# A change to a kernel

A Trainium2 kernel in raw Bass. Each change is traced through the code before it is run; then its result is given, and at the end why.

## The inputs

From the reference program:

~~~python
D_MODEL = 1024
BATCH = 1
SEQ = 2048
DEPTH = 1
DEC_BATCH = 1
DEC_SEQ = 32
PAST_LEN = 512
CHUNK = 64
MIX_WIDTH = D_MODEL
POOL_WIDTH = MIX_WIDTH // 2
POOL_WINDOWS = (2, 4, 8, 16)
POOL_GROUPS = len(POOL_WINDOWS)
POOL_GROUP_WIDTH = POOL_WIDTH // POOL_GROUPS
POOL_HIST = max(POOL_WINDOWS) - 1
SB_WIDTH = MIX_WIDTH - POOL_WIDTH
SB_HEAD_DIM = 64
SB_HEADS = SB_WIDTH // SB_HEAD_DIM
SB_SCALE = 1.0 / math.sqrt(SB_HEAD_DIM)
QBLOCK = 128
D_FF = int(math.ceil(8 * D_MODEL / 3 / 256)) * 256
DEEPNORM_ALPHA = (2 * DEPTH) ** 0.25
DEEPNORM_BETA = (8 * DEPTH) ** -0.25
LN_EPS = 1e-5
kernel_name = "pool_stickbreak_hybrid_stream_step"
_drawn_inputs = setup_inputs
def setup_inputs(seed: int = 0) -> dict:
    key = jax.random.key(seed)
    kk = jax.random.split(key, 20)
    f32 = jnp.float32
    nrm = lambda k, shape: jax.random.normal(k, shape, f32)
    v_col = jnp.concatenate([jnp.ones((POOL_WIDTH + 2 * SB_WIDTH,), f32),
                             jnp.full((SB_WIDTH,), DEEPNORM_BETA, f32)])
    return {
        "x_prompt": nrm(kk[0], (BATCH, SEQ, D_MODEL)),
        "x_sample": nrm(kk[1], (DEC_BATCH, DEC_SEQ, D_MODEL)),
        "cache_k": nrm(kk[2], (DEPTH, DEC_BATCH, PAST_LEN, SB_HEADS, SB_HEAD_DIM)),
        "cache_v": DEEPNORM_BETA * nrm(kk[3], (DEPTH, DEC_BATCH, PAST_LEN, SB_HEADS, SB_HEAD_DIM)),
        "state_pool": nrm(kk[4], (DEPTH, DEC_BATCH, POOL_HIST, POOL_WIDTH)),
        "c_prompt": nrm(kk[5], (BATCH, D_MODEL)),
        "c_sample": nrm(kk[6], (DEC_BATCH, D_MODEL)),
        "w_ada": 0.5 * D_MODEL ** -0.5 * nrm(kk[7], (DEPTH, D_MODEL, 6 * D_MODEL)),
        "b_ada": 0.02 * nrm(kk[8], (DEPTH, 6 * D_MODEL)),
        "w_in": D_MODEL ** -0.5 * nrm(kk[9], (DEPTH, D_MODEL, POOL_WIDTH + 3 * SB_WIDTH)) * v_col,
        "w_pool": POOL_GROUP_WIDTH ** -0.5 * nrm(kk[10], (DEPTH, POOL_GROUPS, POOL_GROUP_WIDTH, POOL_GROUP_WIDTH)),
        "pool_scale": 1.0 + 0.1 * nrm(kk[11], (DEPTH, POOL_WIDTH)),
        "w_o": DEEPNORM_BETA * MIX_WIDTH ** -0.5 * nrm(kk[12], (DEPTH, MIX_WIDTH, D_MODEL)),
        "ln1_g": 1.0 + 0.02 * nrm(kk[13], (DEPTH, D_MODEL)),
        "ln1_b": 0.02 * nrm(kk[14], (DEPTH, D_MODEL)),
        "w_gu": D_MODEL ** -0.5 * nrm(kk[15], (DEPTH, D_MODEL, 2 * D_FF)),
        "w_down": DEEPNORM_BETA * D_FF ** -0.5 * nrm(kk[16], (DEPTH, D_FF, D_MODEL)),
        "ln2_g": 1.0 + 0.02 * nrm(kk[17], (DEPTH, D_MODEL)),
        "ln2_b": 0.02 * nrm(kk[18], (DEPTH, D_MODEL)),
    }
def setup_inputs(seed=0):
    import zlib
    import numpy as np
    out = dict(_drawn_inputs(seed))
    spreads = {}
    factors = {'cache_k': 8.0,
     'cache_v': 7.297,
     'state_pool': 4.718,
     'pool_scale': 5.304,
     'ln1_g': 20.531,
     'ln1_b': 21.55,
     'ln2_g': 23.292,
     'ln2_b': 23.719,
     'w_gu': 3.612,
     'w_down': 3.615}
    for name, (base, spread) in spreads.items():
        noise = np.random.default_rng([zlib.crc32(name.encode()), seed]).standard_normal(out[name].shape)
        drawn = base * np.exp(spread * noise) if base else spread * noise
        out[name] = __import__('jax').numpy.asarray(drawn.astype(out[name].dtype))
    for name, factor in factors.items():
        out[name] = (out[name] * factor).astype(out[name].dtype)
    return out
~~~

## The kernel

This version passes the check below. Parts that the changes do not touch are left out, as marked.

~~~python
import concourse.bass as bass
from concourse import mybir
from contextlib import ExitStack
f32 = mybir.dt.float32
f16 = mybir.dt.float16
bf16 = mybir.dt.bfloat16
i32 = mybir.dt.int32
ALU = mybir.AluOpType
ACT = mybir.ActivationFunctionType
AX = mybir.AxisListType
RMAX = bass.bass_isa.ReduceOp.max
P = 128
D = 1024
KD = D // P
SEQ = 2048
NT = SEQ // P
# ... lines 17 to 26 left out
NF = FF // P
# ... lines 28 to 35 left out
def encoder_step(nc, x_prompt, x_sample, cache_k, cache_v, state_pool, c_prompt, c_sample,
# ... lines 37 to 41 left out
    with ctx:
        def sb(name, shape, dt):
            return ctx.enter_context(nc.sbuf_tensor(name, shape, dt))
        def sem(name):
            return ctx.enter_context(nc.semaphore(name))
# ... lines 47 to 52 left out
        gs_dram = nc.dram_tensor("gs_dram", (NF, P, 7, 2, 512), f16).ap()
# ... lines 54 to 68 left out
        def w32(at, n):
            assert at + n <= WORK, (at, n)
            return work[:, at:at + n]
# ... lines 72 to 75 left out
        C_SGU, C_SWD, C_SWO, C_SMIX = 5, 6, 7, 8
# ... lines 77 to 89 left out
        def c1(i, n=1):
            return col[:, i:i + n]
# ... lines 92 to 145 left out
        D_R = [w32(8192, 1024), w32(9216, 1024)]
        D_X1 = [w32(10240, 1024), w32(11264, 1024)]
        D_XH = [w32(12288, 1024), w32(13312, 1024)]
        D_HF = [w32(14352, 1024), w32(15376, 1024)]
        D_STAT = [w32(22544, 16), w32(22560, 16)]
        E_HID = w16(0, NF * 2 * 768).rearrange("p (j h t) -> p j h t", j=NF, h=2)
        E_X1 = [w32(16896 + 1024 * i, 1024) for i in range(3)]
# ... lines 153 to 161 stand in the diff
        E_SIG2 = w32(32944, 384)
        E_SUM = [w32(22576 + 384 * i, 384) for i in range(3)]
        E_DHL = [w16(at, 2048).rearrange("p (h n) -> p h n", h=2)
                 for at in (24624, 25648, 26672, 27696, 22576, 23600)]
        E_DRAW = [w32(28720 + 1024 * i, 1024) for i in range(3)] + [w32(22576, 1024), w32(23600, 1024)]
        E_TMP = w32(31792, 1024)
        E_SIG, E_T = w32(31792, 384), w32(32176, 384)
# ... lines 169 to 207 left out
            sem("ck_mm"), sem("ck_set"), sem("sz_mm"), sem("ssig"), sem("sprod"), sem("sat_mm"),
            sem("sat_set"), sem("so_mm"), sem("so_split"))
        gate_mm, gate_set = sem("gate_mm"), sem("gate_set")
        wo_raw = sem("wo_raw")
        wo_hi, wo_lo = sem("wo_hi"), sem("wo_lo")
        dx_in = [sem("dx_in0"), sem("dx_in1")]
        d_mm, d_mo, d_res, d_aggr1, d_rstd1 = sem("d_mm"), sem("d_mo"), sem("d_res"), sem("d_aggr1"), sem("d_rstd1")
        d_x1, d_aggr2, d_rstd2, d_xhat = sem("d_x1"), sem("d_aggr2"), sem("d_rstd2"), sem("d_xhat")
        x1_stored = [sem("x1_stored0"), sem("x1_stored1")]
        d_tr, d_full, d_hi, d_lo = sem("d_tr"), sem("d_full"), sem("d_hi"), sem("d_lo")
        gu_raw, gu_hi, gu_lo = sem("gu_raw"), sem("gu_hi"), sem("gu_lo")
        gu_mm, sig_set, hid_set, hid_hi, hid_lo = sem("gu_mm"), sem("sig_set"), sem("hid_set"), sem("hid_hi"), sem("hid_lo")
        wd_raw = [sem(f"wd_raw{i}") for i in range(3)]
        wd_hi, wd_lo, dn_mm = sem("wd_hi"), sem("wd_lo"), sem("dn_mm")
        t_sum, tok_sum, c_set, add_set = sem("t_sum"), sem("tok_sum"), sem("c_set"), sem("add_set")
        gs_stored, gs_in = sem("gs_stored"), [sem("gs_in0"), sem("gs_in1")]
        e_x1, y_stored = [sem(f"e_x1_{i}") for i in range(3)], [sem(f"y_stored{i}") for i in range(3)]
        e_mo, e_res, e_aggr, e_rstd, e_y = sem("e_mo"), sem("e_res"), sem("e_aggr"), sem("e_rstd"), sem("e_y")
        class Steps:
            def __init__(self, eng, sem_):
                self.eng, self.sem, self.n, self.reg, self.lo, self.per = eng, sem_, 0, None, 0, 0
# ... lines 229 to 243 left out
        def tile_cols(t):
            return slice(t * P, t * P + P) if t < NT else slice(SEQ, TOK)
# ... lines 246 to 268 left out
        def hid_n(grp, j, blk):
            return HID_AT[grp] + len(E_BLKS[grp]) * j + blk + 1
        def blk_width(grp, blk):
            return E_BLKS[grp][blk][1]
        def blk_cols(grp, blk):
            return E_BLKS[grp][blk][0] - E_BLKS[grp][0][0]
        LN2_TILES = [*range(14), NT, *range(14, NT)]
# ... lines 276 to 282 stand in the diff
        GS_MM = {key: at + 1 for at, key in enumerate(GS_STEPS)}
        def product_n(grp, q, j):
            return MM_AT[grp - 1] + GS_MM[q, j]
        def copy_n(grp, c, j):
            return 3 * NF * (grp - 1) + 3 * j + c
        def add_n(grp, a, j):
            return 2 * NF * (grp - 1) + 2 * j + a
# ... lines 290 to 316 left out
        w_gu_c = w_gu[0].rearrange("(k p) (w j n) -> j w p k n", p=P, w=2, n=P)
# ... lines 318 to 332 left out
        def _(sp):
# ... lines 334 to 338 left out
            def load_x(t):
                if t >= 8:
                    sp.wait_ge(a_tr, 8 * (t // 4 - 1))
                if t < NT:
# ... lines 343 to 365 left out
            for t in range(8, NT + 1, 2):
# ... lines 367 to 517 left out
            sp.dma_start(D_LN1[0], ln1_g[0:1, :].partition_broadcast(P)).then_inc(ln_in, 16)
            sp.wait_ge(wo_lo, KD)
            sp.dma_start(D_LN1[1], ln1_b[0:1, :].partition_broadcast(P)).then_inc(ln_in, 16)
            sp.wait_ge(av_mm, NTILE)
            sp.dma_start(D_X[1], xp_t[1]).then_inc(dx_in[1], 16)
            sp.dma_start(C_QS, q_s_dram.rearrange("h p t -> p h t")).then_inc(smp_in, 16)
            sp.dma_start(C_KS, k_s_dram.rearrange("h p t -> p h t")).then_inc(smp_in, 16)
            sp.dma_start(C_VN[0:TS, :], nv_s).then_inc(smp_in, 16)
# ... lines 526 to 535 stand in the diff
                sp.wait_ge(d_x1, t + 1)
                sp.dma_start(x1_t[t], D_X1[s]).then_inc(x1_stored[s], 16)
            for t in range(14):
                step_d(t, t % 2)
# ... lines 540 to 548 stand in the diff
            for t in (14, 15):
                sp.wait_ge(d_x1, t + 1)
                sp.dma_start(x1_t[t], D_X1[t % 2]).then_inc(x1_stored[t % 2], 16)
            sp.wait_ge(d_x1, 17)
# ... lines 553 to 571 stand in the diff
            def x1_in(n):
                tile = LN2_TILES[n]
                if n >= 3:
                    sp.wait_ge(y_stored[n % 3], 16 * (n // 3))
                if tile == NT:
                    sp.dma_start(E_X1[n % 3][0:TS, :], x1_dram[SEQ:TOK, :]).then_inc(e_x1[n % 3], 16)
                else:
                    sp.dma_start(E_X1[n % 3], x1_t[tile]).then_inc(e_x1[n % 3], 16)
            def y_out(n):
                tile = LN2_TILES[n]
                sp.wait_ge(e_y, n + 1)
                if tile == NT:
                    sp.dma_start(y_sample[0], E_X1[n % 3][0:TS, :]).then_inc(y_stored[n % 3], 16)
                else:
                    sp.dma_start(yp_t[tile], E_X1[n % 3]).then_inc(y_stored[n % 3], 16)
            for grp in range(3):
# ... lines 588 to 608 stand in the diff
                    if j in (15, 17, 19) and (15, 17, 19).index(j) < len(second):
# ... lines 610 to 616 stand in the diff
                    load_gs(0, 2, 5)
                    load_gs(0, 5, 7)
                    sp.wait_ge(wd_lo, g0 + 2 * NF)
                    load_gs(1, 0, 2)
                    load_gs(1, 2, 5)
                    load_gs(1, 5, 7)
            for n in (15, 16):
                y_out(n)
            for s in range(3):
                sp.wait_ge(y_stored[s], 16 * ((NT - s) // 3 + 1))
        @block.gpsimd
        def _(pool):
# ... lines 629 to 653 left out
            for t in range(NT + 1):
# ... lines 655 to 679 left out
            def head_split(blk, issued):
# ... lines 681 to 689 left out
                pool.tensor_tensor(dst[1], st, dst[0], ALU.subtract).then_inc(o_split, 1)
# ... lines 691 to 697 left out
                    head_split(blk, min(m + 1, NTILE))
                    blk += 1
            def rstd_d(ready, done, n, s):
                pool.wait_ge(ready, n)
                rstd(D_STAT[s]).then_inc(done, 1)
            def lo_d(t, s, rows=P):
                pool.wait_ge(d_hi, t + 1)
# ... lines 705 to 735 stand in the diff
                cols, n = blk_cols(grp, blk), blk_width(grp, blk)
                pool.wait_ge(hid_hi, hid_n(grp, j, blk))
                pool.tensor_tensor(E_HID[:, j, 1, cols:cols + n], E_H[:, 0:n], E_HID[:, j, 0, cols:cols + n],
                                   ALU.subtract).then_inc(hid_lo, 1)
            def lo_half(grp, j, half):
                cols, n = half_cols(grp, half), half_width(grp)
                full = (E_C2, E_C3)[half][:, 0:n]
                pool.wait_ge(hid_hi, half_n(grp, half, j))
                pool.tensor_tensor(E_HID[:, j, 1, cols:cols + n], full, E_HID[:, j, 0, cols:cols + n],
                                   ALU.subtract).then_inc(hid_lo, 1)
# ... lines 746 to 748 left out
            def token_sums(grp):
# ... lines 750 to 756 left out
                def split(q, k, full):
# ... lines 758 to 761 left out
                    return pool.tensor_tensor(lo, full, hi, ALU.subtract)
                pool.wait_ge(gu_mm, MM_AT[grp - 1])
                pool.wait_ge(wd_lo, 2 * NF * (grp - 1) + 2)
                for k in range(4):
# ... lines 766 to 770 left out
                    pool_step(x, s2, x, ALU.subtract)
                    own.done(split(3, k, x))
                    pool_step(s2, s1, s2, ALU.subtract)
                    own.done(split(2, k, s2))
                    pool_step(s1, part(4 + k, 0, 0), part(4 + k, 0, 1), ALU.add)
                    pool_step(s1, s1, s2, ALU.subtract)
                    own.done(split(4, k, s1))
                    own.wait()
                pool.memset(c1(C_SPARE), 0.0).then_inc(tok_sum, 1)
# ... lines 780 to 790 stand in the diff
                            rstd_e(6 * grp - 3 + j)
                        lo_half(grp, j, 1)
                        lo_half(grp, j, 0)
                if grp < 2:
                    token_sums(grp + 1)
                for n, slot in PASSES[2 * grp]:
                    rstd_e(n)
# ... lines 798 to 800 left out
        def _(act):
            act.wait_ge(ct_mm, 1)
            act.activation(A_CSIG, ps[:, 6, 0:16], ACT.Sigmoid).then_inc(ssig, 1)
            def modulate(src_bank, full, t, s, vec, group, done, rows=P):
                for k in range(KD):
                    ins = act.activation(full[:, k * P:k * P + rows],
                                         ps[:, src_bank + k // 4, (k % 4) * P:(k % 4) * P + rows], ACT.Identity,
# ... lines 808 to 810 left out
            def hi_part(t, full, full_done, hi_done, rows=P):
                act.wait_ge(full_done, t + 1)
                act.activation(hidden_t[:, :, 0, tile_cols(t)], full.rearrange("p (k t) -> p k t", k=KD)[:, :, 0:rows],
                               ACT.Identity).then_inc(hi_done, 1)
            def full_a(g, k):
# ... lines 816 to 819 left out
                act.activation(A_FULL[:, k // 2, k % 2, :], ps[:, 4 + k % 4, :], ACT.Identity,
                               scale=mod_t[:, 1, k, 0:1], bias=mod_t[:, 0, k, 0:1]).then_inc(a_full, 1)
            def high_a(g, q):
                act.wait_ge(a_full, 8 * g + 2 * q + 2)
                act.activation(hidden_t[:, 2 * q:2 * q + 2, 0, BLK * g:BLK * (g + 1)], A_FULL[:, q, :, :],
                               ACT.Identity).then_inc(a_hi, 1)
# ... lines 826 to 832 left out
            def sample_a():
                act.wait_ge(a_tr, 33)
                for k in range(KD):
                    ins = act.activation(A_SFULL[:, k, :], ps[:, 4, TS * k:TS * (k + 1)], ACT.Identity,
# ... lines 837 to 839 left out
                act.activation(hidden_t[:, :, 0, SEQ:TOK], A_SFULL, ACT.Identity).then_inc(a_hi, 1)
            act.wait_ge(mod_set, 1)
            def w_split(c, s):
                act.wait_ge(w_s, c + 1)
                act.activation(B_HL[s][:, 0:KD * P], B_RAW[s], ACT.Identity,
                               scale=c1(C_W + 2 * s)).then_inc(w_hi, 1)
            def evac_pool(c, s):
                for blk in range(5):
                    act.wait_ge(proj_mm, 5 * c + blk + 1)
                    n = PB if blk < 4 else PB - TS
                    if blk == 4:
                        act.activation(B_U[:, 2080:2080 + TS], ps[:, 4, n:PB], ACT.Identity, scale=c1(C_W + 2 * s + 1))
                    act.activation(B_U[:, 16 + PB * blk:16 + PB * blk + n], ps[:, blk, 0:n], ACT.Identity,
                                   scale=c1(C_W + 2 * s + 1)).then_inc(proj_out, 1)
            def evac(c, s, dst, blk):
                act.wait_ge(proj_mm, 5 * c + blk + 1)
                act.activation(dst[:, PB * blk:PB * (blk + 1)], ps[:, blk, 0:PB], ACT.Identity,
                               scale=c1(C_W + 2 * s + 1)).then_inc(proj_out, 1)
            def wpool_evac(g):
                for blk in range(5):
# ... lines 860 to 862 left out
                    act.activation(B_S[g % 2][:, BLK * blk:BLK * blk + n], ps[:, 5 + m % 2, 0:n], ACT.Identity,
# ... lines 864 to 878 left out
            def high_part(c, src):
                act.wait_ge(proj_out, 5 * c + 5)
                act.activation(B_THL[c % 2][:, 0, :], src[:, 0:SEQ], ACT.Identity,
# ... lines 882 to 891 left out
            def rows_out(m):
# ... lines 893 to 896 left out
                act.activation(B_STG[m % 4][0:rows, 0:n], ps[0:rows, 5 + m % 2, 0:n], ACT.Identity).then_inc(kvt_out, 1)
            for c in range(8, 16):
# ... lines 899 to 902 left out
                elif c > 9:
# ... lines 904 to 906 left out
                elif 12 <= c < 14:
                    act.wait_ge(k_stored[s], 64)
                elif c >= 14:
# ... lines 910 to 928 left out
            def plus(m):
# ... lines 930 to 934 left out
                elif u == 2 and j == 0:
# ... lines 936 to 939 left out
                if j == 0 and u in ADA_AT:
# ... lines 941 to 943 left out
                    act.activation(MOD_ROW, ps[:, 0, 256:512], ACT.Identity).then_inc(mod_new, 1)
# ... lines 945 to 950 left out
            def at_copy(k):
# ... lines 952 to 958 left out
                act.activation(C_AT[k % 4][:, j0:BLK], ps[:, 4 + k % 2, j0:BLK], ACT.Identity,
                               scale=c1(C_SMIX)).then_inc(at_act, 1)
            def head_low(blk, k):
# ... lines 962 to 964 left out
                act.activation(C_OLOW[0:HD, :], ps[HD:P, 6 + blk % 2, :], ACT.Identity).then_inc(o_low, 1)
            def pool_high(g, q):
# ... lines 967 to 971 left out
                act.activation(hidden_t[:, g, 0, at], C_POOL[:, at], ACT.Identity, scale=c1(C_SMIX)).then_inc(pool_hi, 1)
            def wo_high(k):
# ... lines 974 to 977 left out
                act.activation(D_WO[k][:, 0, :], D_RAW[k], ACT.Identity, scale=c1(C_SWO)).then_inc(wo_hi, 1)
# ... lines 979 to 1001 left out
                for dst, sc in ((C_SP[g], -SCALE), (C_SA[g], SCALE)):
                    act.activation(dst[:, 0:PAST], ps[:, 6, 0:PAST], ACT.Sigmoid, scale=sc).then_inc(ssig, 1)
                    act.activation(dst[:, PAST:PAST + TS], ps[:, 7, 0:TS], ACT.Sigmoid, scale=sc).then_inc(ssig, 1)
            def tile_d(t, s, first=False, rows=P, group=0):
                act.wait_ge(d_tr, t + 1)
                if not first:
                    act.wait_ge(d_lo, t - 1)
                modulate(4, D_HF[s], t, s, 3, group, d_full, rows)
                hi_part(t, D_HF[s], d_full, d_hi, rows)
            def gu_split(n, s, used):
# ... lines 1012 to 1026 stand in the diff
                act.wait_ge(gu_mm, m)
                if m > 1:
                    act.wait_ge(hid_set, m - 1)
                if grp and j == 0 and blk == 0:
                    act.wait_ge(e_res, 6 * grp)
                act.activation(E_SIG[:, 0:n], ps[:, 2 * blk, 0:n], ACT.Sigmoid, scale=c1(C_F1)).then_inc(sig_set, 1)
                act.wait_ge(hid_set, m)
                act.activation(E_HID[:, j, 0, cols:cols + n], E_H[:, 0:n], ACT.Identity).then_inc(hid_hi, 1)
            def copy1(grp, j):
                n = half_width(grp)
                act.wait_ge(gu_mm, product_n(grp, 1, j))
                if j >= 2:
                    act.wait_ge(hid_set, half_n(grp, 0, j - 2))
                elif j == 1:
                    act.wait_ge(e_res, 6 * grp)
                act.activation(E_C1[j % 2][:, 0:n], ps[:, 3 * (j % 2), 0:n], ACT.Identity).then_inc(c_set, 1)
            def copy2(grp, j):
                n = half_width(grp)
                act.wait_ge(gu_mm, product_n(grp, 6, j))
                if j:
                    act.wait_ge(hid_lo, half_n(grp, 0, j - 1))
                act.activation(E_C2[:, 0:n], ps[:, 3 * (j % 2), 0:n], ACT.Identity).then_inc(c_set, 1)
            def copy3(grp, j):
                n = half_width(grp)
                act.wait_ge(gu_mm, product_n(grp, 7, j))
                if j:
                    act.wait_ge(hid_lo, half_n(grp, 1, j - 1))
                act.activation(E_C3[:, 0:n], ps[:, 3 * (j % 2), 0:n], ACT.Identity).then_inc(c_set, 1)
# ... lines 1055 to 1062 left out
            def sigmoid2(grp, j):
                n = half_width(grp)
                act.wait_ge(gu_mm, product_n(grp, 4, j))
                act.wait_ge(add_set, add_n(grp, 2, j))
                act.activation(E_SIG2[:, 0:n], ps[:, 3 * (j % 2), 0:n], ACT.Sigmoid, scale=c1(C_F1)).then_inc(sig_set, 1)
            def high_half(grp, j, half):
                n, cols = half_width(grp), half_cols(grp, half)
                act.wait_ge(hid_set, half_n(grp, half, j))
                act.activation(E_HID[:, j, 0, cols:cols + n], (E_C2, E_C3)[half][:, 0:n],
                               ACT.Identity).then_inc(hid_hi, 1)
            def load_dn(g):
                if g >= 3:
                    act.wait_ge(wd_lo, g - 2)
                j = g % NF
                act.dma_start(draw_home(g), w_down[0, P * j:P * (j + 1), :]).then_inc(wd_raw[g % 3], 16)
            def dn_split(g):
                act.wait_ge(wd_raw[g % 3], 16 * (g // 3 + 1))
                act.activation(E_DHL[slab_home(g)][:, 0, :], draw_home(g), ACT.Identity,
                               scale=c1(C_SWD)).then_inc(wd_hi, 1)
                if 2 <= g % (2 * NF) < 2 * NF - 2:
                    load_dn(g + 2)
            def gate_rows(b):
                act.wait_ge(gate_mm, b + 3)
                act.activation(E_G2[:, b, :], ps[:, 4 + 2 * b:6 + 2 * b, :].rearrange("p a n -> p (a n)"),
                               ACT.Identity).then_inc(gate_set, 1)
            for t in range(15):
                if t == 14:
                    act.wait_ge(so_mm, 2)
                    act.activation(E_TMP, ps[:, 6:8, :].rearrange("p a n -> p (a n)"), ACT.Identity).then_inc(parts_copied, 1)
# ... lines 1092 to 1103 stand in the diff
            def rest_of_slabs(g0):
                load_dn(g0 + 3)
                for g in range(g0 + 2, g0 + 2 * NF):
                    if g0 + 4 <= g < g0 + 2 * NF - 2:
                        act.wait_ge(dn_mm, slab_used(g - 4))
                    elif g == g0 + 2 * NF - 2 and g0 < 4 * NF:
# ... lines 1110 to 1144 stand in the diff
                g0 = 2 * NF * grp
                copy1(grp, 0)
                for j in range(NF):
                    if j:
                        high_half(grp, j - 1, 0)
                    if j == NF - 2:
                        load_dn(g0)
                        load_dn(g0 + 1)
                    sigmoid1(grp, j)
                    copy2(grp, j)
                    if j == NF - 1:
                        act.wait_ge(gu_mm, product_n(grp, 3, NF - 2))
# ... lines 1157 to 1160 left out
                    else:
                        load_dn(g0 + 2)
# ... lines 1163 to 1165 left out
                act.wait_ge(gu_mm, MM_AT[grp])
                rest_of_slabs(g0)
        @block.vector
        def _(v):
# ... lines 1170 to 1190 left out
            def xhat_a(t, rows=P):
                x, stat = A_X[t % 8][0:rows, :], A_STAT[t % 8][0:rows, :]
                v.wait_ge(a_rstd, t + 1)
                v.tensor_scalar(x, x, stat[:, 12:13], stat[:, 15:16], ALU.subtract, ALU.mult).then_inc(a_xhat, 1)
            def low_a(g, q):
                v.wait_ge(a_hi, 4 * g + q + 1)
                hi, lo = [hidden_t[:, 2 * q:2 * q + 2, half, BLK * g:BLK * (g + 1)] for half in range(2)]
                v.tensor_tensor(lo, A_FULL[:, q, :, :], hi, ALU.subtract).then_inc(a_lo, 1)
# ... lines 1199 to 1261 left out
            def prep_scale(c):
# ... lines 1263 to 1269 left out
                if 8 <= c < 12:
                    pair = c - 8
                    step(v.tensor_tensor(small[:, 83:84], c1(C_TF + pair), c1(C_TF + 4 + pair), ALU.mult))
                    for i, sign in enumerate((-SCALE, SCALE)):
                        own.done(v.tensor_scalar(c1(C_Z + 2 * pair + i), small[:, 83:84], sign, None, ALU.mult))
                v.tensor_tensor(c1(C_W + 2 * s + 1), c1(C_W + 2 * s + 1), c1(C_FH), ALU.mult).then_inc(w_s, 1)
            def prep_low(c):
                s = c % 2
                v.wait_ge(w_hi, c + 1)
                v.scalar_tensor_tensor(B_HL[s][:, KD * P:2 * KD * P], B_RAW[s], c1(C_W + 2 * s),
                                       B_HL[s][:, 0:KD * P], ALU.mult, ALU.subtract).then_inc(w_lo, 1)
            def pool_rows(g):
# ... lines 1282 to 1294 left out
                own.done(v.scalar_tensor_tensor(dst[:, first:UW], src[:, first:UW], 1.0 / win,
                                                B_U[:, first:UW], ALU.mult, ALU.subtract))
                step(v.tensor_tensor(dst[:, 16:first], src[:, 16:first], c1(C_INV, win - 1), ALU.mult))
                v.tensor_tensor(dst[:, 16:first], dst[:, 16:first], B_U[:, 16:first],
                                ALU.subtract).then_inc(pooled_set, 1)
# ... lines 1300 to 1306 left out
            def low_part(c, src):
                v.wait_ge(t_hi, c - 3)
                v.scalar_tensor_tensor(B_THL[c % 2][:, 1, :], src[:, 0:SEQ], c1(C_TS + c - 4), B_THL[c % 2][:, 0, :],
                                       ALU.mult, ALU.subtract).then_inc(t_lo, 1)
# ... lines 1311 to 1331 left out
            for g in range(4):
                for q in range(4):
                    t = 4 * g + 8 + q
                    if t <= NT:
                        stats_a(t, P if t < NT else TS)
# ... lines 1337 to 1339 left out
                    if t <= NT and (q == 3 or t == NT):
                        xhat_a(t, P if t < NT else TS)
            v.wait_ge(a_hi, 17)
            v.tensor_tensor(hidden_t[:, :, 1, SEQ:TOK], A_SFULL, hidden_t[:, :, 0, SEQ:TOK],
                            ALU.subtract).then_inc(a_lo, 1)
# ... lines 1345 to 1432 left out
            def pool_low(g, q):
# ... lines 1434 to 1438 left out
                v.scalar_tensor_tensor(hidden_t[:, g, 1, at], C_POOL[:, at], c1(C_SMIX), hidden_t[:, g, 0, at],
                                       ALU.mult, ALU.subtract).then_inc(pool_lo, 1)
            def wo_low(k):
                v.wait_ge(wo_hi, k + 1)
                v.scalar_tensor_tensor(D_WO[k][:, 1, :], D_RAW[k], c1(C_SWO), D_WO[k][:, 0, :],
                                       ALU.mult, ALU.subtract).then_inc(wo_lo, 1)
# ... lines 1445 to 1450 left out
            def fin_scales():
# ... lines 1452 to 1454 left out
                pow2(top[:, 0:3], c1(C_SGU, 3), c1(C_FGU, 3), 3)
# ... lines 1456 to 1506 left out
            def sample_out():
# ... lines 1508 to 1511 left out
                v.tensor_tensor(hidden_t[:, 4:8, 1, SEQ:TOK], st, hidden_t[:, 4:8, 0, SEQ:TOK],
                                ALU.subtract).then_inc(so_split, 1)
# ... lines 1514 to 1520 left out
            def front_d(t):
                s, rows, group = t % 2, P if t < NT else TS, t // NT
                r, bank0 = slice(0, rows), 2 * s if t < NT else 6
                v.wait_ge(d_mm, t + 1)
# ... lines 1525 to 1532 left out
            def xhat_d(t):
                s, r = t % 2, slice(0, P if t < NT else TS)
# ... lines 1535 to 1537 left out
                v.tensor_scalar(D_XH[s][r, :], D_X1[s][r, :], D_STAT[s][r, 12:13], D_STAT[s][r, 15:16],
                                ALU.subtract, ALU.mult).then_inc(d_xhat, 1)
            def back_d(t):
                s, rows = t % 2, P if t < NT else TS
# ... lines 1542 to 1544 left out
                    v.wait_ge(ln_in, 64)
                step(v.scalar_tensor_tensor(D_R[s][r, :], D_R[s][r, :], stat[r, 12:13], D_LN1[0][r, :],
                                            ALU.subtract, ALU.mult))
                if t >= 2:
                    v.wait_ge(x1_stored[s], 16 * (t // 2))
                    v.wait_ge(d_xhat, t - 1)
                v.scalar_tensor_tensor(D_X1[s][r, :], D_R[s][r, :], stat[r, 15:16], D_LN1[1][r, :],
                                       ALU.mult, ALU.add).then_inc(d_x1, 1)
# ... lines 1553 to 1566 stand in the diff
            for t in range(NT + 1):
                front_d(t)
                if t:
                    xhat_d(t - 1)
                back_d(t)
                if t in (0, 1):
                    keys_turned(2 * t)
                    keys_turned(2 * t + 1)
                if t in (3, 4):
                    sample_weights(t - 3)
                if t in (5, 6):
                    sample_turned(t - 5)
                if t == 7:
                    sample_out()
# ... lines 1581 to 1590 stand in the diff
                gate = ps[:, 2 * blk, 0:n]
                up = ps[:, 2 * blk + 1, 0:n]
                v.wait_ge(sig_set, m)
                step(v.scalar_tensor_tensor(E_T[:, 0:n], gate, c1(C_F1), E_SIG[:, 0:n], ALU.mult, ALU.mult))
                if m > 1:
                    v.wait_ge(hid_lo, m - 1)
                v.scalar_tensor_tensor(E_H[:, 0:n], up, c1(C_F2), E_T[:, 0:n],
                                       ALU.mult, ALU.mult).then_inc(hid_set, 1)
            def gate1(grp, j):
                n = half_width(grp)
                v.wait_ge(gu_mm, product_n(grp, 2, j))
# ... lines 1602 to 1609 left out
            def up2(grp, j):
                n = half_width(grp)
                v.wait_ge(gu_mm, product_n(grp, 5, j))
# ... lines 1613 to 1623 left out
            def hidden1(grp, j):
                n = half_width(grp)
                v.wait_ge(gu_mm, product_n(grp, 3, j))
# ... lines 1627 to 1630 left out
            def dn_low(g):
                v.wait_ge(wd_hi, g + 1)
                home = E_DHL[slab_home(g)]
                v.scalar_tensor_tensor(home[:, 1, :], draw_home(g), c1(C_SWD), home[:, 0, :],
                                       ALU.mult, ALU.subtract).then_inc(wd_lo, 1)
            SLOT_OF = dict(pair for tiles in PASSES for pair in tiles)
            def rows_of(n):
                return slice(0, TS if LN2_TILES[n] == NT else P)
            def summed(n):
                r, bank0 = rows_of(n), 2 * SLOT_OF[n]
                group = 1 if LN2_TILES[n] == NT else 0
                if LN2_TILES[n] == NT:
# ... lines 1643 to 1661 left out
            def normed(n):
                r = rows_of(n)
                x, stat = E_X1[n % 3][r, :], E_STAT[n % 3][r, :]
                v.wait_ge(e_rstd, n + 1)
                step(v.scalar_tensor_tensor(x, x, stat[:, 12:13], ln2_rows[r, 0, :], ALU.subtract, ALU.mult))
                v.scalar_tensor_tensor(x, x, stat[:, 15:16], ln2_rows[r, 1, :],
                                       ALU.mult, ALU.add).then_inc(e_y, 1)
            v.wait_ge(ln_in, 64)
            for grp in range(3):
# ... lines 1671 to 1687 stand in the diff
                            own.wait()
                        continue
                    gate1(grp, j)
                    gated1(grp, j)
                    if j < 3:
                        counted(6 * grp - 3 + j)
                    if j == NF - 1:
# ... lines 1695 to 1704 left out
                for j in range(NF):
                    dn_low(g0 + NF + j)
                    if j == 2:
                        for n in first:
                            if LN2_TILES[n] == NT:
# ... lines 1710 to 1724 left out
        def _(pe):
# ... lines 1726 to 1822 left out
            def turn_sample():
                pe.wait_ge(a_xhat, NT + 1)
# ... lines 1825 to 1900 left out
            def first_mix(k):
# ... lines 1902 to 1911 left out
                if k == KD - 1:
                    mm.then_inc(d_mm, 1)
# ... lines 1914 to 1989 left out
            def mix_out(t, s):
# ... lines 1991 to 2000 left out
                mm.then_inc(d_mm, 1)
# ... lines 2002 to 2022 left out
            for t in range(2, NT + 1):
                if t < NT:
# ... lines 2025 to 2038 left out
                    pe.wait_ge(so_split, 1)
                    gate_turn(1, 6)
            pe.wait_ge(parts_copied, 1)
            fold_sample(6, d_mm)
            bank_free = [(d_mo, NT - 1), (d_mo, NT), None, None]
            def free_banks(slot, after):
                pe.wait_ge(*bank_free[slot])
# ... lines 2046 to 2053 stand in the diff
                        for k in range(KD):
                            for wh, xh in TERMS:
                                mm = pe.matmul(ps[:, 2 * blk + w, 0:width], E_GHL[s][:, wh, w, k, :],
                                               hidden_t[:, k, xh, at:at + width],
                                               start=(k == 0 and (wh, xh) == (0, 0)),
                                               stop=(k == KD - 1 and (wh, xh) == TERMS[-1]))
                    mm.then_inc(gu_mm, 1)
                    if grp == 0 and j == 0:
                        turn(15 + blk, 1 - blk, D_XH, d_xhat, d_tr, 4, d_full, P if blk == 0 else TS)
            def product(grp, q, j):
# ... lines 2064 to 2069 left out
                elif q == 2 and j >= 2:
                    pe.wait_ge(add_set, add_n(grp, 1, j - 2))
                elif q == 5 and j >= 2:
                    pe.wait_ge(hid_set, half_n(grp, 0, j - 2))
                elif q in (6, 7, 4):
                    pe.wait_ge(c_set, copy_n(grp, {6: 1, 7: 2, 4: 3}[q], j))
                elif q == 3:
# ... lines 2077 to 2089 left out
                mm.then_inc(gu_mm, 1)
            def gate_turn2(b):
                pe.wait_ge(d_full, NT + 1)
                pe.wait_ge(d_mo, NT + 1)
# ... lines 2094 to 2098 left out
            def down(p):
                grp = p // 2
                nb = len(E_BLKS[grp])
                for j, i in down_steps(p):
                    n, slot = PASSES[p][i]
                    g, tile = NF * p + j, LN2_TILES[n]
                    rows = TS if tile == NT else P
# ... lines 2106 to 2114 left out
                    for half in range(2):
                        for term, (wh, xh) in enumerate(TERMS):
                            m = 3 * j + term
                            if tile == NT:
# ... lines 2119 to 2128 left out
            for grp in range(3):
# ... lines 2130 to 2132 left out
                elif grp == 1:
                    pe.wait_ge(d_hi, NT + 1)
                    pe.wait_ge(d_lo, NT + 1)
# ... lines 2136 to 2169 left out
~~~

## The check

Each version is built for the chip and then run in the instruction-level simulator with its race detector on. The run must end, and the outputs must be finite and agree with the reference within bounds. A version can fail by a data race, a semaphore race, a deadlock, NaN or inf, wrong values, a read of memory that it has not written, or a refusal by the build. The simulator fills memory that was never written with NaN and refuses most reads of bytes that still belong to an earlier tile.

## Change 1, to the kernel above

~~~diff
--- before.py
+++ after.py
@@ -153,9 +153,9 @@
         E_G2 = w32(19968, 2048).rearrange("p (b n) -> p b n", b=2)
         E_H = w32(22016, 384)
         E_STAT = [w32(22400 + 16 * i, 16) for i in range(3)]
-        E_GRAW = w32(22576, 2048)
+        E_GRAW = [w32(22576, 2048), w32(16896, 2048)]
         E_GHL = [w16(24624 + 2048 * s, 4096).rearrange("p (h w k n) -> p h w k n", h=2, w=2, k=KD) for s in range(2)]
-        E_TSUM = [w32(30768, 512), w32(31280, 512)]
+        E_TSUM = [w32(at, 512) for at in (30768, 31280, 18944, 19456)]
         E_THL = w16(28720, 4096).rearrange("p (q h n) -> p q h n", q=4, h=2)
         E_GS = [w16(24624 + 3584 * s, 7168).rearrange("p (q h k n) -> p q h k n", q=7, h=2, k=4) for s in range(2)]
         E_C1, E_C2, E_C3 = [w32(22016, 384), w32(31792, 384)], w32(32176, 384), w32(32560, 384)
@@ -276,7 +276,15 @@
         PASSES = [((0, 3), (1, 0), (2, 1)), ((3, 2), (4, 3), (5, 1)), ((6, 3), (7, 0), (8, 1)),
                   ((9, 2), (10, 3), (11, 1)), ((12, 3), (13, 0), (14, 1)), ((15, 2), (16, 3))]
         GS_AT = {1: 0, 2: 1, 6: 2, 5: 3, 7: 4, 4: 5, 3: 6}
-        T_AT = (1, 0, 3, 2)
+        T_AT = (1, 0, 2, 3)
+        def graw_home(m):
+            return E_GRAW[0 if m == 0 or m % 2 else 1]
+        def std_n(n):
+            return 5 * n - 3 if n else 1
+        def sum_n(m, i):
+            return (5 * m - 2 if m < NF else 5 * NF - 3) + i
+        def stored_n(m):
+            return 48 + 64 * m if m < NF else 64 * NF
         GS_STEPS = [(1, 0)] + [(q, j + (q == 1)) for j in range(NF) for q in (2, 6, 5, 7, 1, 4, 3)
                                if (q, j) != (1, NF - 1)]
         MM_AT = (2 * NF, 9 * NF, 16 * NF)
@@ -526,10 +534,10 @@
             sp.dma_start(C_CV, cache_v[0, 0].rearrange("(i p) h d -> p i (h d)", p=P)).then_inc(smp_in, 16)
             def load_dx(t, s):
                 sp.dma_start(D_X[s], xp_t[t]).then_inc(dx_in[s], 16)
-            def load_gu(c):
+            def load_gu(m):
                 for w in range(2):
-                    sp.dma_start(E_GRAW[:, 1024 * w:1024 * (w + 1)].rearrange("p (k n) -> p k n", k=KD),
-                                 w_gu_c[c, w]).then_inc(gu_raw, 16)
+                    sp.dma_start(graw_home(m)[:, 1024 * w:1024 * (w + 1)].rearrange("p (k n) -> p k n", k=KD),
+                                 w_gu_c[m % NF, w]).then_inc(gu_raw, 16)
             def step_d(t, s):
                 sp.wait_ge(d_res, t + 1)
                 load_dx(t + 2, s)
@@ -540,9 +548,8 @@
                 if t == 8:
                     sp.wait_ge(so_split, 1)
                     load_gu(0)
-                if t == 13:
+                if t == 12:
                     sp.wait_ge(gu_lo, 1)
-                    sp.wait_ge(t_sum, 4)
                     load_gu(1)
             sp.wait_ge(d_res, 15)
             sp.dma_start(D_X[0][0:TS, :], x_sample[0]).then_inc(dx_in[0], 16)
@@ -553,19 +560,25 @@
             sp.dma_start(x1_dram[SEQ:TOK, :], D_X1[0][0:TS, :]).then_inc(x1_stored[0], 16)
             sp.wait_ge(x1_stored[0], 9 * 16)
             sp.wait_ge(x1_stored[1], 8 * 16)
-            def next_gu(c):
-                sp.wait_ge(gu_lo, 5 * c - 4)
-                sp.wait_ge(t_sum, 4 * c)
-                load_gu(c)
-            def store_gs(n):
+            def next_gu(m):
+                if m == 2:
+                    sp.wait_ge(d_mm, NT + 1)
+                    sp.wait_ge(d_x1, NT + 1)
+                else:
+                    sp.wait_ge(gu_lo, std_n(m - 2))
+                    sp.wait_ge(t_sum, 4 * (m - 2))
+                load_gu(m)
+            def store_blocks(n):
                 half = E_GHL[n % 2].rearrange("p h w k n -> p h (w k n)")
-                sp.wait_ge(gu_lo, 5 * n + 5)
-                if n:
-                    sp.wait_ge(gs_stored, 64 * n)
                 sp.dma_start(gs_dram[n, :, 0], half[:, :, 0:512]).then_inc(gs_stored, 16)
                 sp.dma_start(gs_dram[n, :, 1], half[:, :, 512:1024]).then_inc(gs_stored, 16)
                 sp.dma_start(gs_dram[n, :, 6], half[:, :, 1536:2048]).then_inc(gs_stored, 16)
-                sp.dma_start(gs_dram[n, :, 2:6], E_THL).then_inc(gs_stored, 16)
+            def store_gs(m):
+                sp.wait_ge(gu_lo, sum_n(m, 3))
+                sp.wait_ge(gs_stored, stored_n(m - 1))
+                if m < NF:
+                    store_blocks(m)
+                sp.dma_start(gs_dram[m % NF, :, 2:6], E_THL).then_inc(gs_stored, 16)
             def load_gs(j, first, last):
                 sp.dma_start(E_GS[j % 2][:, first:last].rearrange("p q h k n -> p q h (k n)"),
                              gs_dram[j, :, first:last]).then_inc(gs_in[j % 2], 16)
@@ -588,21 +601,24 @@
                 n0, g0 = 6 * grp, 2 * NF * grp
                 for c in range(NF):
                     if grp == 0:
-                        store_gs(c)
-                        if c + 2 < NF:
+                        if c == 0:
+                            store_blocks(0)
+                        if c + 2 <= NF:
                             next_gu(c + 2)
+                        store_gs(c + 1)
                     elif c + 2 < NF:
                         for q, first, last in ((2, 0, 2), (7, 2, 5), (3, 5, 7)):
                             sp.wait_ge(gu_mm, product_n(grp, q, c))
                             load_gs(c + 2, first, last)
                     if grp and 3 <= c < 6:
                         y_out(n0 - 3 + c - 3)
-                    if 8 <= c < 11:
-                        if grp == 0 and c == 8:
-                            sp.wait_ge(d_x1, NT + 1)
-                            sp.wait_ge(gu_mm, 1)
+                    if grp and 8 <= c < 11:
                         x1_in(n0 + c - 8)
                 first, second = PASSES[2 * grp], PASSES[2 * grp + 1]
+                if grp == 0:
+                    sp.wait_ge(gu_mm, 2 * NF)
+                    for n in range(3):
+                        x1_in(n)
                 for j in range(NF):
                     if j in (8, 10, 13):
                         y_out(first[(8, 10, 13).index(j)][0])
@@ -610,7 +626,7 @@
                         x1_in(second[(15, 17, 19).index(j)][0])
                 if grp < 2:
                     if grp == 0:
-                        sp.wait_ge(gs_stored, 64 * NF)
+                        sp.wait_ge(gs_stored, stored_n(NF))
                     sp.wait_ge(dn_mm, slab_used(g0 + 2 * NF - 4))
                     load_gs(0, 0, 2)
                     sp.wait_ge(dn_mm, slab_used(g0 + 2 * NF - 3))
@@ -705,31 +721,24 @@
                 pool.tensor_tensor(hidden_t[:, :, 1, tile_cols(t)],
                                    D_HF[s].rearrange("p (k t) -> p k t", k=KD)[:, :, 0:rows],
                                    hidden_t[:, :, 0, tile_cols(t)], ALU.subtract).then_inc(d_lo, 1)
-            def weight_sums(n, pair):
-                b11, b21, b12, b22 = [E_GRAW[:, 512 * i:512 * (i + 1)] for i in range(4)]
+            def weight_sums(m, pair):
+                b11, b21, b12, b22 = [graw_home(m)[:, 512 * i:512 * (i + 1)] for i in range(4)]
                 if pair == 0:
-                    pool.wait_ge(gu_raw, 32 * (n + 1))
-                    if n:
-                        pool.wait_ge(gu_lo, 5 * n)
+                    pool.wait_ge(gu_raw, 32 * (m + 1))
+                    if m > 1:
+                        pool.wait_ge(gu_lo, sum_n(m - 1, 3))
                     pool.tensor_tensor(E_TSUM[0], b12, b11, ALU.subtract).then_inc(t_sum, 1)
-                    pool.wait_ge(t_sum, 4 * n + 1)
+                    pool.wait_ge(t_sum, 4 * m - 3)
                     pool.tensor_tensor(E_TSUM[1], b22, E_TSUM[0], ALU.subtract).then_inc(t_sum, 1)
                 else:
-                    pool.wait_ge(t_sum, 4 * n + 2)
-                    pool.wait_ge(gu_lo, 5 * n + 2)
-                    pool.tensor_tensor(E_TSUM[0], b21, E_TSUM[1], ALU.subtract).then_inc(t_sum, 1)
-                    pool.wait_ge(t_sum, 4 * n + 3)
-                    pool.wait_ge(gu_lo, 5 * n + 3)
-                    pool.tensor_tensor(E_TSUM[1], b22, b12, ALU.subtract).then_inc(t_sum, 1)
+                    pool.tensor_tensor(E_TSUM[2], b22, b12, ALU.subtract).then_inc(t_sum, 1)
+                    pool.wait_ge(t_sum, 4 * m - 2)
+                    pool.tensor_tensor(E_TSUM[3], b21, E_TSUM[1], ALU.subtract).then_inc(t_sum, 1)
             for t in range(NT + 1):
                 rstd_d(d_aggr1, d_rstd1, t + 1, t % 2)
                 if t >= 2:
                     lo_d(t - 2, t % 2)
                 rstd_d(d_aggr2, d_rstd2, t + 1, t % 2)
-                if t == 12:
-                    weight_sums(0, 0)
-                if t == 14:
-                    weight_sums(0, 1)
             lo_d(15, 1)
             lo_d(16, 0, TS)
             def lo_hid(grp, j, blk):
@@ -780,11 +789,9 @@
             for grp in range(3):
                 for j in range(NF):
                     if grp == 0:
-                        if j + 1 < NF:
-                            weight_sums(j + 1, 0)
+                        weight_sums(j + 1, 0)
                         lo_hid(grp, j, 0)
-                        if j + 1 < NF:
-                            weight_sums(j + 1, 1)
+                        weight_sums(j + 1, 1)
                         lo_hid(grp, j, 1)
                     else:
                         if j < 3:
@@ -1012,15 +1019,15 @@
                 act.wait_ge(gu_raw, 32 * (n + 1))
                 if used is not None:
                     act.wait_ge(gu_mm, used)
-                    act.wait_ge(gs_stored, 64 * (n - 1))
-                act.activation(E_GHL[s][:, 0, :, :, :].rearrange("p w k n -> p (w k n)"), E_GRAW, ACT.Identity,
+                    act.wait_ge(gs_stored, stored_n(n - 2))
+                act.activation(E_GHL[s][:, 0, :, :, :].rearrange("p w k n -> p (w k n)"), graw_home(n), ACT.Identity,
                                scale=c1(C_SGU)).then_inc(gu_hi, 1)
-            def sum_split(n, pair):
+            def sum_split(m, pair):
                 for i in range(2 * pair, 2 * pair + 2):
-                    act.wait_ge(t_sum, 4 * n + i + 1)
-                    if n and i == 0:
-                        act.wait_ge(gs_stored, 64 * n)
-                    act.activation(E_THL[:, T_AT[i], 0, :], E_TSUM[i % 2], ACT.Identity,
+                    act.wait_ge(t_sum, 4 * m - 3 + i)
+                    if m > 1 and i == 0:
+                        act.wait_ge(gs_stored, stored_n(m - 1))
+                    act.activation(E_THL[:, T_AT[i], 0, :], E_TSUM[i], ACT.Identity,
                                    scale=c1(C_SGU)).then_inc(gu_hi, 1)
             def hidden(grp, j, blk):
                 m, n, cols = hid_n(grp, j, blk), blk_width(grp, blk), blk_cols(grp, blk)
@@ -1092,12 +1099,8 @@
                 tile_d(t, t % 2, t < 2)
                 if t in (1, 2):
                     sample_sigmoids(t - 1)
-                if t == 9:
-                    gu_split(0, 0, None)
-                if t == 13:
-                    sum_split(0, 0)
-                if t == 14:
-                    sum_split(0, 1)
+                if t in (9, 12):
+                    gu_split(t // 3 - 3, t // 3 - 3, None)
             def first_slabs(g0):
                 dn_split(g0)
                 dn_split(g0 + 1)
@@ -1110,35 +1113,33 @@
                         act.wait_ge(tok_sum, g0 // (2 * NF) + 1)
                     dn_split(g)
             for j in range(NF):
-                if j + 1 < NF:
-                    gu_split(j + 1, (j + 1) % 2, 2 * j if j else None)
+                if j == 0:
+                    tile_d(15, 1, False, P, 0)
+                elif j + 1 < NF:
+                    gu_split(j + 1, (j + 1) % 2, 2 * j)
                 else:
-                    act.wait_ge(gu_lo, 5 * NF - 4)
-                    act.wait_ge(t_sum, 4 * NF)
+                    act.wait_ge(gu_lo, std_n(NF - 1))
+                    act.wait_ge(t_sum, 4 * (NF - 1))
                     load_dn(0)
                     load_dn(1)
-                if j == 0:
-                    tile_d(15, 1, False, P, 0)
                 hidden(0, j, 0)
                 if j == 0:
                     tile_d(16, 0, False, TS, 1)
-                if j + 1 < NF:
-                    sum_split(j + 1, 0)
-                else:
+                sum_split(j + 1, 0)
+                if j + 1 == NF:
                     act.wait_ge(gu_mm, 2 * NF - 2)
-                    act.wait_ge(gs_stored, 64 * (NF - 1))
+                    act.wait_ge(gs_stored, stored_n(NF - 2))
                     first_slabs(0)
-                    act.wait_ge(gs_stored, 64 * NF)
-                    load_dn(2)
                 hidden(0, j, 1)
-                if j + 1 < NF:
-                    sum_split(j + 1, 1)
+                sum_split(j + 1, 1)
                 if j == 0:
                     act.wait_ge(x1_stored[0], 144)
                     act.wait_ge(x1_stored[1], 128)
                     act.wait_ge(d_x1, NT + 1)
                 if j in (1, 2):
                     gate_rows(j - 1)
+            act.wait_ge(gs_stored, stored_n(NF))
+            load_dn(2)
             act.wait_ge(gu_mm, MM_AT[0])
             rest_of_slabs(0)
             for grp in (1, 2):
@@ -1553,14 +1554,14 @@
                 v.wait_ge(d_x1, t + 1)
                 stats(D_X1[s], stat, rows, d_aggr2)
             def gu_low(n, s):
-                v.wait_ge(gu_hi, 5 * n + 1)
-                v.scalar_tensor_tensor(E_GHL[s][:, 1, :, :, :].rearrange("p w k n -> p (w k n)"), E_GRAW, c1(C_SGU),
+                v.wait_ge(gu_hi, std_n(n))
+                v.scalar_tensor_tensor(E_GHL[s][:, 1, :, :, :].rearrange("p w k n -> p (w k n)"), graw_home(n), c1(C_SGU),
                                        E_GHL[s][:, 0, :, :, :].rearrange("p w k n -> p (w k n)"),
                                        ALU.mult, ALU.subtract).then_inc(gu_lo, 1)
-            def sum_low(n, pair):
+            def sum_low(m, pair):
                 for i in range(2 * pair, 2 * pair + 2):
-                    v.wait_ge(gu_hi, 5 * n + i + 2)
-                    v.scalar_tensor_tensor(E_THL[:, T_AT[i], 1, :], E_TSUM[i % 2], c1(C_SGU), E_THL[:, T_AT[i], 0, :],
+                    v.wait_ge(gu_hi, sum_n(m, i))
+                    v.scalar_tensor_tensor(E_THL[:, T_AT[i], 1, :], E_TSUM[i], c1(C_SGU), E_THL[:, T_AT[i], 0, :],
                                            ALU.mult, ALU.subtract).then_inc(gu_lo, 1)
             gate_rows(0, 4)
             v.wait_ge(gate_set, 1)
@@ -1581,10 +1582,8 @@
                 if t == 9:
                     gate_rows(1, 6)
                     v.wait_ge(gate_set, 2)
-                if t == 11:
-                    gu_low(0, 0)
-                if t in (14, 15):
-                    sum_low(0, t - 14)
+                if t in (12, 15):
+                    gu_low(t // 3 - 4, t // 3 - 4)
             xhat_d(NT)
             def hidden(grp, j, blk):
                 m, n = hid_n(grp, j, blk), blk_width(grp, blk)
@@ -1671,17 +1670,15 @@
                 g0 = 2 * NF * grp
                 for j in range(NF):
                     if grp == 0:
-                        if j + 1 < NF:
+                        if 0 < j < NF - 1:
                             gu_low(j + 1, (j + 1) % 2)
                         hidden(0, j, 0)
-                        if j + 1 < NF:
-                            sum_low(j + 1, 0)
-                        else:
+                        sum_low(j + 1, 0)
+                        if j == NF - 1:
                             dn_low(0)
                             dn_low(1)
                         hidden(0, j, 1)
-                        if j + 1 < NF:
-                            sum_low(j + 1, 1)
+                        sum_low(j + 1, 1)
                         if j == 0:
                             for s in range(3):
                                 own.done(v.memset(E_STAT[s], 1.0))
@@ -2046,8 +2043,8 @@
                 bank_free[slot] = after
             def gate_up(grp, j):
                 n, s = NF * grp + j, j % 2
-                pe.wait_ge(gu_hi, 5 * n + 1)
-                pe.wait_ge(gu_lo, 5 * n + 1)
+                pe.wait_ge(gu_hi, std_n(n))
+                pe.wait_ge(gu_lo, std_n(n))
                 for blk, (at, width) in enumerate(E_BLKS[grp]):
                     free_banks(blk, (hid_set, hid_n(grp, j, blk)))
                     for w in range(2):
~~~

### Trace

1. The hunks in diff order.
- Buffers: `E_GRAW` becomes two homes (22576 and 16896, 2048 words each); `E_TSUM` gets slots 2 and 3 at 18944 and 19456.
- Helpers: `T_AT` is now (1, 0, 2, 3); `graw_home`, `std_n`, `sum_n`, `stored_n` are added.
- SP: `load_gu(m)` takes m up to NF, and the second load moves to t == 12; `next_gu`, `store_blocks`, `store_gs` are rewritten; the first `x1_in` calls move behind the chunk loop; the `gs_stored` total becomes `stored_n(NF)`.
- Pool: `weight_sums` for m = 1..NF, none in the tile loop.
- ACT: `gu_split` at t = 9 and 12; `sum_split(j + 1, ...)` for every j; `load_dn` waits are altered.
- Vector: `gu_low` at t = 12 and 15, `sum_low(j + 1, ...)`.
- PE: `gate_up` waits on `std_n`.

2. Sizes. D_FF = 11 * 256 = 2816, so NF = 22. Home 0 serves m = 0 and the odd m, home 1 serves m = 2, 4, ..., 22. `w_gu_c[m % NF, w]` makes m = 22 a reload of chunk 0, whose sums were not made the first time. Home 1 spans 16896..18944 and the new `E_TSUM` slots 18944..19968; together they are exactly the three `E_X1` slots. `E_G2` begins at 19968, so it is clear.

3. Do the split counters agree? ACT: `gu_split(0)` and `gu_split(1)` give `gu_hi` 1 and 2; `std_n` gives 1 and 2. At j = 0 `sum_split(1, ...)` gives 3..6; `sum_n(1, 0)` = 3. At j = 1 `gu_split(2)` gives 7 = `std_n(2)`, and sums 8..11 follow. At j = 20 `gu_split(21)` gives 102, sums 103..106. At j = 21 only sums, 107..110; `sum_n(22, 0)` = 107. Vector increments `gu_lo` in the same order, `if 0 < j < NF - 1` skipping the same two trips. The counts match.

4. `t_sum` rises by four per m from m = 1: 1..4, 5..8, ..., 85..88. `sum_split` waits 4m - 3 + i, and slot i is distinct for each sum. `weight_sums(m, 0)` waits `sum_n(m - 1, 3)` before slots are overwritten, and slot 3 reads slot 1 behind `t_sum` 4m - 2. Sum 2 is now b22 - b12 and goes to `E_THL` place 2; sum 3 is b21 minus slot 1 and goes to place 3. The old pairing was 3 to 2 and 2 to 3, so the values keep their places.

5. `gs_stored`: `store_blocks(0)` adds 48, each m = 1..21 adds 64, m = 22 adds 16. The total is 48 + 1344 + 16 = 1408 = 64 * 22. `store_gs(m)` waits `stored_n(m - 1)` before issuing, so only one group of stores is outstanding. `store_blocks(0)` has no wait of its own, but the same queue passed `sp.wait_ge(gu_lo, 1)` at t == 12. This closes.

6. Can the moved `x1_in` overwrite sums in use? `store_gs(22)` precedes it and waits `gu_lo` 110, which follows the last read of slot 3 and, through `t_sum`, of home 1. Closed. `load_dn(0)` now waits `std_n(21)` = 102 and `t_sum` 84; home 0's last user is m = 21, so both readers are past.

7. First writes to home 1 and slots 2, 3: `next_gu(2)` waits `d_mm` 17 and `d_x1` 17. Pool reaches `weight_sums(1, 1)` only after `lo_hid(0, 0, 0)`, which waits `hid_hi` after the first gate product and Vector's `back_d(16)`. The earlier tenants' definitions are left out, as are those under the earlier write of `E_GHL[1]`.

8. Does the one semaphore `gu_raw` still identify a load? Each load issues two DMAs with `.then_inc(gu_raw, 16)`, and both `gu_split(n)` and `weight_sums(m, 0)` wait 32(n + 1). Load 1 follows `gu_lo` 1, so load 0 had landed. Load 2 follows `d_x1` 17; Vector runs `gu_low(1)` at t = 15 ahead of `back_d(16)`, and that needs `gu_hi` 2, hence `gu_raw` 64. Load 1 had landed too.

9. Load 3, in trip c = 1. Between load 2 and load 3 SP runs `store_gs(1)`, which waits `gu_lo` 6 and `gs_stored` 48, issues stores, then `next_gu(3)` waits `gu_lo` `std_n(1)` = 2 and `t_sum` 4. Does any of these follow load 2's arrival? `gu_lo` 6 comes from `sum_low(1, 1)` at j = 0. The first consumers of load 2 are `gu_split(2)` on ACT at j = 1, after `sum_split(1, 1)`, and `weight_sums(2, 0)` on Pool, after `weight_sums(1, 1)`. `t_sum` 4 belongs to m = 1. None requires `gu_raw` 96.

10. So loads 2 and 3 can be in flight together on `gu_raw`. From 64, load 2 owes 32 and load 3 adds up to 32 more. `act.wait_ge(gu_raw, 96)` can be met by a mixture of both loads' increments with load 2 not landed. The Trainium skill's DMA page says exactly this: two DMAs in flight sharing one semaphore let the wait pass early, and completion is not FIFO per issuing engine. The old `next_gu(c)` waited `gu_lo` 5c - 4, which is `gu_low(c - 1)` and so proved the preceding load landed; the new wait goes back to m - 2.

11. A middle trip: load 12 at c = 10 follows `store_gs(10)` (`gu_lo` 51) and waits `gu_lo` 47, `t_sum` 40; `gu_split(11)` would give `gu_hi` 52, later than all of these, so load 11 may be pending. The last, load 22, waits `gu_lo` 97 and `t_sum` 80 after `store_gs(20)` (`gu_lo` 101), while load 21 is certified only by 102. The hole repeats on every trip from load 3.

12. Deadlock check: `store_gs(1)` needs the j = 0 work, which needs loads 0 and 1 only; `next_gu(2)` needs D-phase work not waiting on load 2. No cycle appears.

13. Weighing: counts, values and slot reuse hold. The unordered increments of `gu_raw` exist on every schedule of the code, although actual timing might let load 2 land first. A detector that tracks which increments can satisfy a wait should report it at load 3. Early reading of home 1 would be the consequence, so a semaphore race is forecast; passing remains possible only if same-queue loads are treated as ordered.

Verdict before the run: it fails with a semaphore race (chance of passing: 14 in 100).

### Result

The version failed with a semaphore race.

~~~text
SemaphoreRace: SP (I-531) increments semaphore 223:gu_raw from 96 to 112 and is not ordered after Activation (I-5951)'s wait for it >= 96, which can be met by SP (I-521) (incremented it to 80), SP (I-522) (incremented it to 96) and also by SP (I-522) (incremented it to 96) and this update: on hardware the wait may pass after either.
~~~

## Trying a fix

Steps 9 and 10 found this. I-521 and I-522 are the two DMAs of load 2 (80, 96); I-531 is the first of load 3, racing with `gu_split(2)`'s wait for 96. Before issuing load m, SP must know that `gu_raw` has reached 32m; one wait in `next_gu` mends every trip.

~~~diff
--- before.py
+++ after.py
@@ -562,4 +562,5 @@
             sp.wait_ge(x1_stored[1], 8 * 16)
             def next_gu(m):
+                sp.wait_ge(gu_raw, 32 * m)
                 if m == 2:
                     sp.wait_ge(d_mm, NT + 1)
~~~

Loads 0 to m - 1 add exactly 32m, so the new wait puts load m after every increment that a consumer's wait for 32m counts. Two homes remain, and load m still does not wait for load m - 1 to be consumed. The added wait needs only DMAs already issued, so it adds no cycle. Left-out earlier tenants of home 1 and slots 2 and 3, or a slip late in the chunk loop, could still surface. Chance of passing: 82 in 100.

The patched version passed the check.

The pass confirms that one wait per reload closes the race that ended the run, and that no second fault lay behind it in the simulator; the patched version was not run on a chip. The patch cures the fault. It keeps both homes but gives up having two `load_gu` loads in flight. A semaphore for each home, with its own count, would keep that overlap.

## Why change 1 failed

The rule is the checker's: an increment that a wait did not count, and that can help to meet it in place of one that it counted, must be ordered after that wait, or after the increments that it counted. Before the change, `next_gu(c)` waited for `gu_lo` 5c - 4, which is `gu_low(c - 1)`, so the previous load had landed.

The Trainium skill's DMA page reports stale data on trn2 when two in-flight DMAs share a semaphore, so a chip could split a half-arrived `E_GRAW[1]`; not run.

The trace in hindsight. Steps 9 and 10 decided it, and both hold. Recounted: `gu_lo` 51 and 47 and `gu_hi` 52 at load 12, and `gu_lo` 101, 97 and 102 at load 22, all hold. Step 6's closing of `load_dn(0)` rests on `draw_home`, which is left out, and step 7 says that earlier tenants are left out. The patched version keeps the new homes, slots and counters, so its pass settles those doubts and step 12's deadlock question for the simulator.

To carry over. When a single buffer becomes two and the reload wait moves back from the previous load to the one before it, check whether both loads still increment one semaphore. A cumulative count on it then no longer shows which load has landed, unless something else orders the later load after the landing of the earlier one, as the patch does, or after the wait for it.
